# A change to a kernel

A Trainium2 kernel in raw Bass. Each change is traced through the code before it is run; then its result is given, and at the end why.

## The inputs

From the reference program:

~~~python
D_MODEL = 1024
BATCH = 1
SEQ = 256
DEPTH = 2
GRID_W = 64
CTX_LEN = 256
NORM_EPS = 1e-6
ROPE_BASE = 10000.0
DEEPNORM_ALPHA = (2.0 * DEPTH) ** 0.25
DEEPNORM_BETA = (8.0 * DEPTH) ** -0.25
MLA_HEADS = 8
MLA_Q_LORA = 256
MLA_KV_LORA = 128
MLA_NOPE = 64
MLA_ROPE = 32
MLA_V = 64
MLA_SCALE = (MLA_NOPE + MLA_ROPE) ** -0.5
DN_HEADS = 8
DN_HEAD_DIM = 64
DN_WIDTH = DN_HEADS * DN_HEAD_DIM
DN_CONV = 5
DN_CHUNK = 64
GQA_HEADS = 8
GQA_KV_HEADS = 2
GQA_GROUP = GQA_HEADS // GQA_KV_HEADS
GQA_HEAD_DIM = 64
GQA_SCALE = GQA_HEAD_DIM ** -0.5
WINDOW = 128
Q_BLOCK = 128
N_EXPERTS = 64
TOP_K = 8
N_GROUPS = 8
TOPK_GROUPS = 4
EXPERT_DIM = 256
SHARED_DIM = 256
ROUTED_SCALE = 2.5
EXPERT_BLOCK = 128
IN_SIZES = (MLA_Q_LORA, MLA_KV_LORA, MLA_ROPE,
            3 * DN_WIDTH, 2 * DN_HEADS, 2 * DN_HEADS, DN_WIDTH,
            GQA_HEADS * GQA_HEAD_DIM, GQA_KV_HEADS * GQA_HEAD_DIM, GQA_KV_HEADS * GQA_HEAD_DIM,
            3 * D_MODEL)
D_IN = sum(IN_SIZES)
~~~

The reference program's inputs, by name, type and shape:

~~~text
x: float32 [1, 256, 1024]
c: float32 [1, 1024]
ctx: float32 [1, 256, 1024]
c_ctx: float32 [1024]
w_ada: float32 [2, 1024, 6144]
b_ada: float32 [2, 6144]
w_in: float32 [2, 1024, 6336]
mla_q_norm: float32 [2, 256]
mla_kv_norm: float32 [2, 128]
w_uq: float32 [2, 256, 768]
w_ukv: float32 [2, 128, 1024]
dn_conv: float32 [2, 5, 1536]
dn_a_log: float32 [2, 2, 8]
dn_dt_bias: float32 [2, 2, 8]
dn_norm: float32 [2, 64]
gqa_sink: float32 [2, 8]
w_o_mla: float32 [2, 512, 1024]
w_o_dn: float32 [2, 512, 1024]
w_o_gqa: float32 [2, 512, 1024]
w_out: float32 [2, 1024, 1024]
ln1_g: float32 [2, 1024]
ln1_b: float32 [2, 1024]
w_router: float32 [2, 1024, 64]
router_bias: float32 [2, 64]
w_exp_gate: float32 [2, 64, 1024, 256]
w_exp_up: float32 [2, 64, 1024, 256]
w_exp_down: float32 [2, 64, 256, 1024]
w_sh_gate: float32 [2, 1024, 256]
w_sh_up: float32 [2, 1024, 256]
w_sh_down: float32 [2, 256, 1024]
ln2_g: float32 [2, 1024]
ln2_b: float32 [2, 1024]
~~~

## The kernel

This version passes the check below. Parts that the changes do not touch are left out, as marked.

~~~python
from contextlib import ExitStack
import numpy as np
import concourse.bass as bass
from concourse import mybir
F32 = mybir.dt.float32
I32 = mybir.dt.int32
ALU = mybir.AluOpType
ACT = mybir.ActivationFunctionType
AX = mybir.AxisListType
P = 128
D = 1024
KT = D // P
DEPTH = 2
SEG = 256
T = 2 * SEG
NT = T // P
# ... lines 17 to 20 left out
H = 8
# ... lines 22 to 28 left out
CH = 64
DW = H * HD
NE, TOPK, NG, TOPG = 64, 8, 8, 4
FE = 256
ROUTED_SCALE = 2.5
CAP = 64
SLOTS = 4
TURNS = (32, 24)
NBASE = TURNS[0] * 2 + 2
AFTER_A = 1 << 17
FAR = 1 << 14
# ... lines 40 to 45 left out
def constants():
# ... lines 47 to 73 left out
        for f, nm in ((np.cos, "cos"), (np.sin, "sin")):
# ... lines 75 to 81 left out
    parts["iota"] = np.tile(i[None, :], (P, 1))
# ... lines 83 to 94 left out
class Chain:
    def __init__(self, eng, sem):
        self.eng, self.sem, self.n = eng, sem, 0
    def add(self, ins):
        ins.then_inc(self.sem, 1)
        self.n += 1
    def sync(self):
        self.eng.wait_ge(self.sem, self.n)
    def run(self, ins):
        self.add(ins)
        self.sync()
def trunk(nc, a, out, depth=DEPTH):
    with ExitStack() as ctx:
# ... lines 108 to 111 left out
        def sem(name):
            if name not in taken:
                taken[name] = shared[len(taken)]
            return taken[name]
        def own_sem(name):
            return ctx.enter_context(nc.semaphore(name))
        X = sb("X", [P, NT, D])
# ... lines 119 to 126 left out
        NPAIR = sb("NPAIR", [1, 1], I32)
# ... lines 128 to 131 left out
        PS = ctx.enter_context(nc.psum_tensor("PS", [P, 8, 512], F32))
# ... lines 133 to 136 left out
        def cst(name):
            o, n = CAT[name]
            return CB[:, o:o + n]
        ident = cst("ident")
        def ar(off, *dims):
            n = int(np.prod(dims))
            v = AR[:, off:off + n]
            if len(dims) == 1:
                return v
            names = "abcde"[:len(dims)]
            return v.rearrange(f"p ({' '.join(names)}) -> p {' '.join(names)}", **{c: k for c, k in zip(names[1:], dims[1:])})
# ... lines 148 to 154 left out
        s_bar = own_sem("s_bar")
        s_act = own_sem("s_act_chain")
        s_dve = own_sem("s_dve_chain")
        s_pool = own_sem("s_pool_chain")
        s_const = own_sem("s_const")
        s_slot = [own_sem(f"s_slot{i}") for i in range(3)]
        s_wfree = own_sem("s_wfree")
# ... lines 162 to 200 left out
        def slot(key, off=0, *dims):
            base = RING[:, where[key] % 3, off:off + int(np.prod(dims))]
            return base.rearrange("p (k n) -> p k n", k=dims[0])
        def landed(pe, key):
            n = where[key]
            pe.wait_ge(s_slot[n % 3], ready[n])
        phases = []
# ... lines 208 to 213 stand in the diff
            for k in range(KT):
                for q in range(4):
                    m = e.matmul(PS[32 * q:32 * q + 32, b, off:off + P], CS[:, k, :], w[:, k, q * P:(q + 1) * P], start=k == 0, stop=k == KT - 1)
            return m
        def ada_bias(e, l, i, row, s):
            n = row.shape[1]
            for q in range(4):
# ... lines 221 to 249 left out
        def stage_start():
            s_c, s_ct, s_cs, s_b, s_ps, s_ev, s_rt, s_mt, s_tp, s_te, s_ted = (
                sem(f"s_u0_{x}") for x in ("c", "ct", "cs", "b", "ps", "ev", "rt", "mt", "tp", "te", "ted"))
            s_id, s_x = sem("s_u0_id"), [sem(f"s_u0_x{t}") for t in range(NT)]
# ... lines 254 to 256 left out
            def act(e, ch):
                e.dma_start(cr[0:KT], a["c_ctx"].rearrange("(k p) -> k p", p=P)).then_inc(s_c, 16)
                e.dma_start(cr[KT:2 * KT], a["c"][0].rearrange("(k p) -> k p", p=P)).then_inc(s_c, 16)
                e.wait_ge(s_ct, 1)
                e.activation(CS.rearrange("p k (r g) -> p k r g", g=2), PS[:, 7, 0:2 * KT].rearrange("p (o g k) -> p k o g", o=1, g=2).broadcast_to([P, KT, 16, 2]), ACT.Silu).then_inc(s_cs, 1)
# ... lines 262 to 269 left out
            def pe(e):
# ... lines 271 to 281 left out
                e.transpose(PS[:, 7, 0:2 * KT], cr, ident[0:2 * KT, 0:2 * KT]).then_inc(s_ct, 1)
                e.wait_ge(s_cs, 1)
                for i, chunk in enumerate(ADA_FIRST):
# ... lines 285 to 292 left out
                    e.sem_inc(s_wfree, 1)
# ... lines 294 to 299 left out
            def dve(e, ch):
                e.wait_ge(s_b, 64)
# ... lines 302 to 315 left out
        def stage_z(l, t0):
            s_ps, s_ea, s_ed = (sem(f"s_z_{x}") for x in ("ps", "ea", "ed"))
            s_te, s_ted = sem("s_u0_te"), sem("s_u0_ted")
# ... lines 319 to 333 left out
            def pe(e):
                for i, (c, t, dst, n) in enumerate(items):
# ... lines 336 to 345 left out
                    if i + 1 == len(items) or items[i + 1][0] != c:
                        e.wait_ge(s_ps, i + 1)
                        e.sem_inc(s_wfree, 1)
# ... lines 349 to 359 left out
        O_MLA, O_GQA, _ = OT
# ... lines 361 to 365 left out
        def stage_mla(l, t0):
            s_g, s_ms, s_rt, s_cn, s_tp, s_te, s_pj, s_pe_, s_rq, s_kk, s_hp, s_he = (
                sem(f"s_ml_{x}") for x in ("g", "ms", "rt", "cn", "tp", "te", "pj", "ev", "rq", "kk", "hp", "he"))
            gain = sm(0, 384)
            ss, rt = sm(384, 8), sm(392, 8)
# ... lines 371 to 377 left out
            def act(e, ch):
# ... lines 379 to 381 left out
                e.activation(rt, ss, ACT.Sqrt).then_inc(s_rt, 1)
                for t in range(NT):
                    e.wait_ge(s_tp, t + 1)
                    lo = 0 if t >= t0 else 2
                    e.activation(cT[:, lo:3, t * P:(t + 1) * P],
                                 PS[:, t % 2, lo * P:384].rearrange("p (k q) -> p k q", q=P), ACT.Copy).then_inc(s_te, 1)
                for i, (kind, t) in enumerate(jobs):
                    o = tile[:, i % 2, :].rearrange("p (h n) -> p h n", h=H)
                    if i >= 2:
                        e.wait_ge(s_hp, 2 * (i - 1))
                    for g in range(2):
                        e.wait_ge(s_pj, 2 * i + g + 1)
                        b = PS[:, 2 + g, :]
                        if kind == "q":
                            e.activation(o[:, 4 * g:4 * g + 4, :], b[:, 0:384].rearrange("p (h n) -> p h n", h=4), ACT.Copy).then_inc(s_pe_, 1)
# ... lines 397 to 512 left out
        def stage_attend(l, gqa, t0):
            nm = f"s_at{int(gqa)}_"
            s_sc, s_mx, s_ex, s_es, s_p, s_t, s_pt, s_pv, s_o = (sem(nm + x) for x in ("sc", "mx", "ex", "es", "p", "t", "pt", "pv", "o"))
# ... lines 516 to 519 left out
            nmx, rs, es, rr, ds = (sm(16 + 8 * i, 8) for i in range(5))
# ... lines 521 to 534 left out
            def pe(e):
                def scores(s):
                    t, hp = steps[s]
# ... lines 538 to 565 left out
                def values(s):
                    t, hp = steps[s]
# ... lines 568 to 599 left out
            def act(e, ch):
                for s in range(n + late + 1):
# ... lines 602 to 622 left out
                    if p >= 0:
                        t, hp = steps[p]
                        e.wait_ge(s_pv, 2 * p + 2)
                        e.activation(dst[:, hp, t * P:(t + 1) * P], PS[:, 6, 0:P], ACT.Copy).then_inc(s_o, 1)
            def sp(e):
# ... lines 628 to 630 left out
            def sp_after(e):
                if l == 0 and gqa:
                    e.wait_ge(s_ae, len(ADA_LATER))
                    for part in parts:
                        ada_store(e, *part, s_ab)
                    e.wait_ge(s_ab, 96 * len(parts))
            def dve(e, ch):
# ... lines 638 to 640 left out
                for s in range(n + lag):
                    if s < n:
                        t, hp = steps[s]
# ... lines 644 to 700 left out
        def stage_dn_prep(l, t0):
            nm = f"s_dp_"
            s_w, s_zp, s_xc, s_cv, s_sl, s_tp, s_te, s_cw, s_ab, s_sq, s_ss, s_rt, s_sc, s_nrm, s_nrp, s_qp, s_qe, s_g, s_gp, s_ga, s_gb, s_gz, s_rv, s_bg, s_dz, s_m, s_cd, s_df, s_e = (
# ... lines 704 to 711 left out
            rt, ss = sm(640, NT, 16), sm(912, NT, 16)
# ... lines 713 to 925 left out
            def pool(e, ch):
                e.wait_ge(s_zp, 4)
                e.wait_ge(s_g, 2)
                tri = cst("tri").rearrange("p (a b n) -> p a b n", a=1, b=1).broadcast_to([P, 2, 4, CH])
                for u in range(2):
                    m = e.tensor_tensor(DD[:, :, u], per_parity(g2[:, u, 0]), tri, ALU.mult)
                m.then_inc(s_m, 1)
                eye = cst("eye").rearrange("p (o a w) -> p o a w", o=1, w=2)
                ch.run(e.tensor_copy(odd(W0), eye[:, :, :, 1].broadcast_to([P, 2 * H, CH // 2])))
                e.wait_ge(s_bg, 1)
                for to, of in ((begs, beg), (egcs, egc)):
                    for d in range(2):
                        ch.run(e.tensor_copy(to[half(0), :, d], of[half(0), d]))
                        ch.run(e.tensor_copy(to[half(1), :, d], of[half(1), 1 - d]))
                e.wait_ge(s_dz, 1)
                for u in range(2):
                    e.wait_ge(s_e, u + 1)
                    ch.add(e.tensor_tensor(A0[:, :, u], DD[:, :, u], per_parity(beta[:, u, 0]), ALU.mult))
                ch.sync()
                first = cst("nlvl0").rearrange("p (o n) -> p o n", o=1).broadcast_to([P, 2 * H, CH // 2])
                e.tensor_tensor(even(W0), even(A0), first, ALU.mult)
                e.wait_ge(s_sc, 1)
                for t in range(2, NT):
                    qk = DT[:, t, 0:D].rearrange("p (h n) -> p h n", n=HD)
                    e.tensor_tensor(qk, qk, ss[:, t, :].rearrange("p (h o) -> p h o", o=1).broadcast_to([P, 16, HD]), ALU.mult).then_inc(s_nrp, 1)
# ... lines 951 to 955 left out
        def stage_dn_scan(l, t0):
            nm = f"s_ds_"
# ... lines 958 to 980 left out
            TT = spare(1024, 2, 2, 4, CH)
# ... lines 982 to 1001 left out
            def first(v, s):
# ... lines 1003 to 1024 left out
            def pe(e):
# ... lines 1026 to 1074 left out
                def level_y(s, v, g):
                    e.wait_ge(s_xm[g], 5 * s + v)
                    e.wait_ge(s_tc[g], 5 * s + v)
                    W = W0 if v == 1 else TT
# ... lines 1079 to 1083 left out
                def k_s(s, k):
                    step = 2 * s + k
                    e.wait_ge(s_S, 1 + 2 * step)
                    done = step - 2 * outs[0]
# ... lines 1088 to 1170 left out
            def act(e, ch):
# ... lines 1172 to 1188 left out
                def other_half(s, v):
                    for g in range(2):
# ... lines 1191 to 1196 left out
                        W = W0 if v == 1 else TT
# ... lines 1198 to 1391 left out
        def stage_dn_out(l, t0):
            s_nw, s_sum, s_sq, s_ss, s_rt, s_z, s_o, s_tp, s_te = (sem(f"s_do_{x}") for x in ("nw", "sum", "sq", "ss", "rt", "z", "o", "tp", "te"))
            nw = sm(576, HD)
            ss, rt = sm(640, NT, H), sm(672, NT, H)
# ... lines 1396 to 1398 left out
            tiles = range(t0, NT)
            nt = len(tiles)
            def act(e, ch):
# ... lines 1402 to 1409 left out
                for i, t in enumerate(tiles):
                    e.wait_ge(s_tp, i + 1)
                    e.activation(O_DN[:, :, t * P:(t + 1) * P], PS[:, 4 + i % 2, :].rearrange("p (j q) -> p j q", j=4), ACT.Copy).then_inc(s_te, 1)
# ... lines 1413 to 1444 left out
        def ln_stats(e, ch, t, i, s_var):
            st, mv = sm(0, 2, 6), sm(16 + 4 * i, 2)
# ... lines 1447 to 1461 left out
        def stage_merge(l, t0):
            nm = f"s_mg_"
            s_gp, s_sg, s_op, s_tm, s_mt, s_ld, s_yp, s_ye, s_var, s_std, s_nx, s_next, s_t1, s_u, s_tp, s_te = (
                sem(nm + x) for x in ("gp", "sg", "op", "tm", "mt", "ld", "yp", "ye", "var", "std", "nx", "next", "t1", "u", "tp", "te"))
            s_ud = [sem(f"{nm}ud{i}") for i in range(2)]
# ... lines 1467 to 1474 left out
            tiles = range(t0, NT)
            nt = len(tiles)
            src = (O_MLA, O_DN, O_GQA)
            def pe(e):
                for b in range(3):
                    for mt in range(KT):
# ... lines 1481 to 1484 left out
                        if i >= 2:
                            e.wait_ge(s_sg, i - 1)
                        for k in range(KT):
                            m = e.matmul(PS[:, i % 2, n0:T], w[:, k, (mt % 4) * P:(mt % 4 + 1) * P], UT[:, k, n0:T], start=k == 0, stop=k == KT - 1)
                        m.then_inc(s_gp, 1)
                        if mt % 4 == 3:
                            e.wait_ge(s_gp, i + 1)
                            e.sem_inc(s_wfree, 1)
# ... lines 1493 to 1503 left out
                    e.sem_inc(s_wfree, 1)
# ... lines 1505 to 1507 left out
                for ti in range(nt + 1):
                    if ti < nt:
                        t = tiles[ti]
                        for c in range(2):
# ... lines 1512 to 1514 left out
                            if i >= 4:
                                e.wait_ge(s_ye, i - 3)
                            for k in range(KT):
                                m = e.matmul(PS[:, 4 + i % 4, :], MT[:, k, t * P:(t + 1) * P], w[c][:, k, :], start=k == 0, stop=k == KT - 1)
                            m.then_inc(s_yp, 1)
                    if ti == nt:
                        e.wait_ge(s_yp, 2 * nt)
                        e.sem_inc(s_wfree, 1)
                        e.sem_inc(s_wfree, 1)
# ... lines 1524 to 1533 left out
            def act(e, ch):
# ... lines 1535 to 1537 left out
                for i in range(3 * KT):
                    e.wait_ge(s_gp, i + 1)
                    if i >= KT:
                        e.wait_ge(s_tm, i - KT + 1)
                    e.activation(SGb[:, i % KT, n0:T], PS[:, i % 2, n0:T], ACT.Sigmoid).then_inc(s_sg, 1)
                e.wait_ge(s_op, 3 * KT)
                modulation(e, l, (3, 4), mb, s_next, range(t0 // 2, 2))
                for i, t in enumerate(tiles):
# ... lines 1546 to 1548 left out
                    for g in range(2):
                        e.wait_ge(s_tp, 2 * i + g + 1)
                        e.activation(UT[:, 4 * g:4 * g + 4, t * P:(t + 1) * P],
                                     PS[:, (2 * i + g) % 4, :].rearrange("p (k q) -> p k q", k=4), ACT.Copy).then_inc(s_te, 1)
                for q in range(2):
                    e.wait_ge(s_ud[q], 8 * nt)
            def dve(e, ch):
                for i in range(3 * KT):
                    mt = i % KT
                    e.wait_ge(s_op, i + 1)
                    e.wait_ge(s_sg, i + 1)
# ... lines 1560 to 1562 left out
                    e.tensor_tensor(o, SGb[:, mt, n0:T], PS[:, 2 + i % 2, n0:T], ALU.mult).then_inc(s_tm, 1)
                e.wait_ge(s_ld, 64 if t0 == 0 else 48)
                e.wait_ge(s_next, 64 if t0 == 0 else 32)
                for ti, t in enumerate(tiles):
                    for c in range(2):
                        i = 2 * ti + c
                        e.wait_ge(s_yp, i + 1)
                        o = slice(c * 512, (c + 1) * 512)
                        e.tensor_tensor(ty[:, i % 2, :], PS[:, 4 + i % 4, :], GM[:, t // 2, 0, o], ALU.mult).then_inc(s_ye, 1)
                        e.wait_ge(s_ye, i + 1)
# ... lines 1573 to 1577 left out
                    e.wait_ge(s_t1, ti + 1)
                    if ti >= 2:
                        e.wait_ge(s_tp, 2 * (ti - 1))
                        e.wait_ge(s_ud[ti % 2], 16 * (ti // 2))
                    e.tensor_tensor(u[:, ti % 2, :], tmp[:, ti % 2, :], mb[:, t // 2, 0, :], ALU.add).then_inc(s_u, 1)
            def pool(e, ch):
                for i in range(KT, 3 * KT):
                    e.wait_ge(s_tm, i + 1)
                    if i >= 2 * KT:
                        e.wait_ge(s_mt, i - 2 * KT + 1)
                    mt = i % KT
                    e.tensor_tensor(MT[:, mt, n0:T], MT[:, mt, n0:T], TM[:, i % 2, n0:T], ALU.add).then_inc(s_mt, 1)
            return dict(act=act, pe=pe, dve=dve, pool=pool)
        FS = ar(0, NT, D)
        R0 = 4096
        DEST = ar(R0, NT, NE)
        RV = ar(R0 + 256, NT, NE)
        WK = sm(1000, TOPK, NT)
        M0 = R0 + 512
        XG = ar(M0, 2, 512)
# ... lines 1598 to 1605 stand in the diff
            SC, SEL, MK, W, EQ, CUM, RM, TMP = (ar(Q0 + 256 * i, NT, NE) for i in range(8))
            PR = ar(Q0 + 2048, NT, NG, NG)
            PE_ = ar(Q0 + 2304, NT, NG, NG)
            M8 = ar(Q0 + 2560, NT, NG, 8)
            BIAS = ar(Q0 + 2816, NE)
            CNT, NBK, CB_, T64 = (ar(Q0 + 2880 + 64 * i, NE) for i in range(4))
            HS = ar(Q0 + 3200, 2, FE)
            SGs = ar(Q0 + 3712, 2, FE)
            HTs = ar(Q0 + 4224, 2, 2, P)
            GS, RK, GMK = (sm(128 + 32 * i, NT, NG) for i in range(3))
            V8, NGT, SUM = sm(224, NT, 8), sm(256, NT), sm(260, NT)
            n64 = sm(264, 1)
            be, over, v1, v2, CATOT = (sm(268 + i, 1) for i in range(5))
            NA, CA = (ar(Q0 + 4736 + 64 * i, NE) for i in range(2))
            PLA, PLB = (ar(Q0 + 4864 + 80 * i, NBASE) for i in range(2))
            def tb(v, n):
                return v.rearrange("p (o n) -> p o n", o=1).broadcast_to([P, nt, n])
            def act(e, ch):
                e.dma_start(BIAS, a["router_bias"][l:l + 1, :].broadcast_to([P, NE])).then_inc(s_b, 16)
                e.wait_ge(s_lg, 1)
                e.activation(SC[:, t0:NT], PS[:, 0, t0 * NE:NT * NE].rearrange("p (t n) -> p t n", t=nt), ACT.Sigmoid).then_inc(s_sc, 1)
                for i in range(nt):
                    e.wait_ge(s_gp, i + 1)
                    e.activation(SGs[:, i % 2], PS[:, 2 + i % 2, 0:FE], ACT.Silu).then_inc(s_sg, 1)
                    e.wait_ge(s_hp, i + 1)
                    e.activation(HTs[:, i % 2], PS[:, 4, 0:256].rearrange("p (k q) -> p k q", k=2), ACT.Copy).then_inc(s_he, 1)
# ... lines 1632 to 1644 stand in the diff
                    for k in range(KT):
                        m = e.matmul(PS[:, 0, t * NE:(t + 1) * NE], UT[:, k, t * P:(t + 1) * P], w[:, k, :], start=k == 0, stop=k == KT - 1)
                m.then_inc(s_lg, 1)
                e.wait_ge(s_lg, 1)
                e.sem_inc(s_wfree, 1)
                landed(e, ("shgu", l))
                landed(e, ("shd", l))
                wg, wu = slot(("shgu", l), 0, KT, FE), slot(("shgu", l), KT * FE, KT, FE)
                wd = slot(("shd", l), 0, 2, D)
                for i in range(nt + 1):
                    if i < nt:
                        t = t0 + i
                        if i >= 2:
                            e.wait_ge(s_h, i - 1)
                        for half, ww in ((0, wg), (1, wu)):
# ... lines 1660 to 1665 stand in the diff
                        if j >= 1:
                            e.wait_ge(s_he, j)
# ... lines 1668 to 1681 stand in the diff
                                e.wait_ge(s_ye, 2 * j + c - 1)
                            for k in range(2):
                                m = e.matmul(PS[:, 6 + c, :], HTs[:, j % 2, k, :], wd[:, k, c * 512:(c + 1) * 512], start=k == 0, stop=k == 1)
# ... lines 1685 to 1697 stand in the diff
                for t in tiles:
                    for g in range(NG):
# ... lines 1700 to 1707 stand in the diff
                ch.add(e.tensor_tensor(PR[:, R], gj, gi, ALU.is_gt))
                ch.run(e.tensor_tensor(PE_[:, R], gj, gi, ALU.is_equal))
                ch.run(e.tensor_tensor(PE_[:, R], PE_[:, R], low, ALU.mult))
                ch.run(e.tensor_tensor(PR[:, R], PR[:, R], PE_[:, R], ALU.add))
                ch.run(e.tensor_reduce(RK[:, R], PR[:, R], AX.X, ALU.add))
                ch.run(e.tensor_scalar(GMK[:, R], RK[:, R], float(TOPG), None, ALU.is_lt))
                ch.run(e.tensor_scalar(RK[:, R], GMK[:, R], 1.0, -MASKED, ALU.subtract, ALU.mult))
                def grp(v):
# ... lines 1716 to 1725 left out
                ch.run(e.tensor_reduce(NGT[:, R], MK[:, R], AX.X, ALU.add))
                ch.run(e.tensor_scalar(NGT[:, R], NGT[:, R], -1.0, float(TOPK), ALU.mult, ALU.add))
                ones = cst("ones")[:, 0:NE]
                for t in tiles:
                    ch.add(e.tensor_tensor_scan(CUM[:, t, :], ones, EQ[:, t, :], 0.0, ALU.mult, ALU.add))
                ch.sync()
                ch.run(e.tensor_tensor(CUM[:, R], CUM[:, R], NGT[:, R].rearrange("p (t o) -> p t o", o=1).broadcast_to([P, nt, NE]), ALU.is_le))
# ... lines 1733 to 1773 stand in the diff
                    ch.run(e.tensor_scalar(NA, CNT, float(CAP), None, ALU.is_gt))
                    for m in range(2, T // (2 * CAP) + 1):
                        ch.run(e.scalar_tensor_tensor(out=NA, in0=CNT, scalar=float((2 * m - 1) * CAP), in1=NA, op0=ALU.is_gt, op1=ALU.add))
                    ch.run(e.scalar_tensor_tensor(out=NBK, in0=NA, scalar=-2.0, in1=NBK, op0=ALU.mult, op1=ALU.add))
                    ch.add(e.tensor_tensor_scan(CA, ones, NA, 0.0, ALU.mult, ALU.add))
                    ch.run(e.tensor_tensor_scan(CB_, ones, NBK, 0.0, ALU.mult, ALU.add))
                    ch.run(e.tensor_copy(CATOT, CA[:, NE - 1:NE]))
# ... lines 1781 to 1783 left out
                    ch.run(e.tensor_scalar(T64[:, 0:TURNS[t0 > 0]], cst("iota")[:, 0:TURNS[t0 > 0]], be, None, ALU.is_lt))
                    ch.run(e.tensor_reduce(n64, T64[:, 0:TURNS[t0 > 0]], AX.X, ALU.add))
                    ch.run(e.scalar_tensor_tensor(out=over, in0=n64, scalar=2.0, in1=CA[:, NE - 1:NE], op0=ALU.mult, op1=ALU.subtract))
                    ch.run(e.tensor_scalar(T64, CB_, cst("rowid"), None, ALU.is_le))
                    ch.run(e.tensor_reduce(be, T64, AX.X, ALU.add))
                    ch.add(e.tensor_scalar(BEI[:, 1:2], be, float(NE - 1), None, ALU.min))
                    ch.run(e.tensor_tensor(v1, cst("rowid"), over, ALU.add))
                    ch.run(e.tensor_scalar(T64, CB_, v1, None, ALU.is_le))
                    ch.run(e.tensor_reduce(v2, T64, AX.X, ALU.add))
                    ch.run(e.tensor_scalar(T64, CA, cst("rowid"), None, ALU.is_le))
                    ch.run(e.tensor_reduce(v1, T64, AX.X, ALU.add))
                    ch.run(e.tensor_tensor(v2, v2, v1, ALU.subtract))
# ... lines 1796 to 1801 stand in the diff
                    ch.add(e.tensor_tensor(CA, CA, NA, ALU.subtract))
                    ch.run(e.tensor_scalar(NA, NA, 2.0 * CAP, None, ALU.mult))
                    ch.run(e.tensor_scalar(CA, CA, 2.0 * CAP, 1.0, ALU.mult, ALU.add))
                    ch.add(e.tensor_tensor(DEST[:, R], pos, tb(CA, NE), ALU.add))
                    ch.run(e.tensor_tensor(TMP[:, R], pos, tb(NA, NE), ALU.is_ge))
                    ch.run(e.tensor_tensor(TMP[:, R], TMP[:, R], tb(T64, NE), ALU.mult))
                    ch.run(e.tensor_tensor(DEST[:, R], DEST[:, R], TMP[:, R], ALU.add))
# ... lines 1809 to 1812 left out
                    ch.add(e.tensor_scalar(places[:, :, 0], tb_, 2.0 * CAP, None, ALU.mult))
                    ch.add(e.tensor_scalar(places[:, :, 1], tb_, 2.0 * CAP, float(CAP), ALU.mult, ALU.add))
                    ch.add(e.tensor_scalar(PLB, tb_, -float(CAP), be, ALU.mult, ALU.add))
                    ch.run(e.tensor_scalar(PLA, tb_, CATOT, None, ALU.is_ge))
                    ch.run(e.tensor_tensor(PLB, PLB, PLA, ALU.mult))
                    ch.run(e.tensor_tensor(places[:, :, 0], places[:, :, 0], PLB, ALU.add))
                    ch.run(e.scalar_tensor_tensor(out=places[:, :, 1], in0=PLA, scalar=-float(8 * AFTER_A), in1=places[:, :, 1], op0=ALU.mult, op1=ALU.add))
# ... lines 1820 to 1828 stand in the diff
            return (2, 1, 2, 1) if t0 == 0 else (1, 1, 1, 1)
        def stage_experts(l, t0):
# ... lines 1831 to 1837 stand in the diff
            SGL = ar(M0 + 2560, 2, FE)[half(1)]
            HT = ar(M0 + 3072, 2, 2, CAP)
            YB = ar(M0 + 3328, 2, 512)
            OH = ar(M0 + 4352, NT, CAP)
            ROWS = ar(M0 + 4608, 2, 2, CAP)
            DC = ar(M0 + 4864, NT)
            RC = ar(M0 + 4868, NT)
            LAST = ar(M0 + 4872, 1)
            W = expert_slots()
            per_slot = blocks_of_slots(t0)
# ... lines 1848 to 1856 left out
            def gather(e, b):
                q, col = b % 2, b % nb
                e.indirect_dma_start(out=XG[:, q, :], out_offset=None, in_=u_d.rearrange("t (h n) -> (t h) n", h=2),
                                     in_offset=bass.IndirectOffsetOnAxis(ap=IXG[:, col:col + 1], axis=0),
                                     bounds_check=2 * T - 1, oob_is_err=False).then_inc(s("xg", q), 16)
            def scatter(e, q):
                e.indirect_dma_start(out=y_d.rearrange("t (h n) -> (t h) n", h=2), out_offset=bass.IndirectOffsetOnAxis(ap=IXS[:, q:q + 1], axis=0),
                                     in_=YB[:, q, :], in_offset=None,
                                     bounds_check=2 * TOPK * T - 1, oob_is_err=False).then_inc(s("sc", q), 16)
            def pool(e, ch):
                e.wait_ge(s_own, 4)
                for q in range(2):
                    scatter(e, q)
                for b in range(3):
                    e.wait_ge(s("ixd", b % 2), upto(0, b))
                    if b == 2:
                        e.wait_ge(s("tr", 0), 1)
                    gather(e, b)
                with e.Fori(0, pairs(e)) as i:
                    for b in range(nb + 1):
                        if b < nb:
                            e.wait_ge(s("ixd", 1 - b % 2), upto(i, b + 3))
                            e.sem_inc(s_tick, 1)
                            gather(e, b + 3)
                        if b:
                            e.wait_ge(s("ye", 1 - b % 2), upto(i, b - 1, 2))
                            e.sem_inc(s_tick, 1)
                            scatter(e, 1 - b % 2)
# ... lines 1885 to 1893 left out
            def rows_of_slots(e, q):
                e.matmul(PS[:, 7, CAP:CAP + 1], ROWS[used, q], cst("first32")[used], start=True, stop=True).then_inc(s("ixp", q), 1)
            def down(e, i, b):
                q, sl = b % 2, slot_of[b]
                e.wait_ge(s("hte", q), upto(i, b))
                e.wait_ge(s("ye", q), upto(i, b))
# ... lines 1900 to 1904 left out
            def pe(e):
# ... lines 1906 to 1919 left out
                with e.Fori(0, pairs(e)) as i:
                    for b in range(nb):
                        q, sl = b % 2, slot_of[b]
                        e.wait_ge(s("xt", q), upto(i, b))
                        if b == 0 or slot_of[b - 1] != sl:
                            e.wait_ge(s("wl", sl), i * 48 + 48)
# ... lines 1926 to 1948 left out
            def act(e, ch):
                def turned_rows(q):
                    e.activation(XT[:, q], PS[:, q, :].rearrange("p (k n) -> p k n", k=4), ACT.Copy).then_inc(s("xt", q), 1)
                def both_halves(q):
                    e.activation(ROWS[used, q], PS[used, 7, 0:CAP].rearrange("p (o n) -> p o n", o=1).broadcast_to([32 * len(tiles), 2, CAP]), ACT.Copy).then_inc(s("re", q), 1)
# ... lines 1954 to 1960 left out
                with e.Fori(0, pairs(e)) as i:
                    for b in range(nb):
# ... lines 1963 to 1965 left out
                        e.activation(SGL[:, q, :], PS[half(0), 2 + q, 0:FE], ACT.Silu).then_inc(s("sg", q), 1)
# ... lines 1967 to 1974 left out
                        e.activation(HT[:, q], PS[:, 4, 0:P].rearrange("p (k n) -> p k n", k=2), ACT.Copy).then_inc(s("hte", q), 1)
                n = pairs(e)
                for q in range(2):
                    e.wait_ge(s("xg", q), upto(n, 2 - q) * 16)
                    ch.run(e.activation(LAST, ident[:, 0:1], ACT.Copy))
                    e.wait_ge(s("sc", q), upto(n, 0) * 16)
                    ch.run(e.activation(LAST, ident[:, 0:1], ACT.Copy))
            def dve(e, ch):
                def one_hot(q, blk, sl, turn, own, used=None):
# ... lines 1984 to 1986 left out
                    e.tensor_tensor(DC[:, t0:NT].rearrange("p (t o) -> p t o", o=1), DEST[:, t0:NT, bass.ds(x, 1)],
                                    base[:, bass.ds(blk, 1)].rearrange("p (t o) -> p t o", o=1).broadcast_to([P, len(tiles), 1]), ALU.subtract).then_inc(s_own, 1)
                    e.tensor_copy(RC[:, t0:NT].rearrange("p (t o) -> p t o", o=1), RV[:, t0:NT, bass.ds(x, 1)]).then_inc(s_own, 1)
# ... lines 1990 to 1993 left out
                def indices(b, own):
                    q, col = b % 2, b % nb
                    e.tensor_scalar(IXV[:, col:col + 1], PS[:, 7, CAP:CAP + 1], cst("halfid"), None, ALU.add).then_inc(s_own, 1)
                    e.wait_ge(s_own, own + 1)
                    e.tensor_scalar(IXG[:, col:col + 1], IXV[:, col:col + 1], 2 * FAR | (2 * T - 1), None, ALU.bitwise_and).then_inc(s("ixd", q), 1)
                def results(i, b, own):
                    q = b % 2
                    e.wait_ge(s("y", q), upto(i, b, nb // 2 + 1))
                    e.wait_ge(s("sc", q), upto(i, b) * 16)
                    e.tensor_copy(IXS[:, q:q + 1], IXV[:, b:b + 1]).then_inc(s_own, 1)
                    e.wait_ge(s_own, own + 1)
                    e.tensor_copy(YB[:, q, :], PS[:, 5 + q, :]).then_inc(s("ye", q), 1)
                for q in range(2):
                    for x in ("h", "ye"):
                        e.sem_inc(s(x, q), 1)
                    e.memset(IXS[:, q:q + 1], 2 * FAR).then_inc(s_own, 1)
# ... lines 2010 to 2014 left out
                with e.Fori(0, pairs(e)) as i:
                    for b in range(nb):
# ... lines 2017 to 2019 left out
                        e.wait_ge(s("sg", q), upto(i, b))
                        e.wait_ge(s("ht", q), upto(i, b))
                        e.tensor_tensor(HB[:, q, :], SGL[:, q, :], PS[half(1), 2 + q, 0:FE], ALU.mult).then_inc(s("h", q), 1)
                        own = own + 2
                        if b:
                            results(i, b - 1, own)
                            own = own + 1
                        e.wait_ge(s("ixp", 1 - q), upto(i, b + 3))
# ... lines 2028 to 2049 stand in the diff
            s_ld, s_dg, s_sm, s_dn, s_ad, s_var, s_std, s_x, s_tp, s_te, s_ted, s_out = (
                sem(nm + x) for x in ("ld", "dg", "sm", "dn", "ad", "var", "std", "x", "tp", "te", "ted", "out"))
            NB, KB = 8, 2
            per = TOPK // KB
            s_yr = [sem(f"{nm}yr{i}") for i in range(NB)]
            YR = ar(M0, NB, KB, D)
            GM = ar(M0 + NB * KB * D, 2, 1, D)
            LNB = ar(M0 + NB * KB * D + 2 * D, 2, D)
            DG = ar(M0 + NB * KB * D + 4 * D, 2, TOPK - KB - 1, P)
            tiles = range(t0, NT)
            nt = len(tiles)
# ... lines 2061 to 2065 left out
            def sp(e):
                for i, t in enumerate(tiles):
                    for j in range(per):
# ... lines 2069 to 2074 left out
                        e.dma_start(YR[:, n % NB], y_d.rearrange("(k t) d -> t k d", k=TOPK)[t * P:(t + 1) * P, KB * j:KB * (j + 1), :]).then_inc(s_yr[n % NB], 16)
            def act(e, ch):
# ... lines 2077 to 2086 left out
                for i, t in enumerate(tiles):
# ... lines 2088 to 2097 left out
                    else:
                        e.wait_ge(s_x, i + 1)
                        e.dma_start(out[0, (t - 2) * P:(t - 1) * P, :], X[:, t, :]).then_inc(s_out, 16)
                if not more:
                    e.wait_ge(s_out, 16 * nt)
# ... lines 2103 to 2126 left out
            def dve(e, ch):
                def first(i):
                    t = tiles[i]
                    for k in range(KV):
# ... lines 2131 to 2134 left out
                        e.scalar_tensor_tensor(out=FS[:, t, :], in0=YR[:, (i * per + k // KB) % NB, k % KB, :], scalar=WK[:, k, t:t + 1], in1=FS[:, t, :], op0=ALU.mult, op1=ALU.add).then_inc(s_dn, 1)
# ... lines 2136 to 2155 left out
                if more:
                    e.wait_ge(s_tp, 2 * nt)
# ... lines 2158 to 2175 left out
        last_of = {l: n for n, l in moe_after.items()}
# ... lines 2177 to 2183 left out
        def send(sp, upto):
            nonlocal sent
            for n in range(sent, upto):
                if n >= 3:
                    sp.wait_ge(s_wfree, n - 2)
                for off, src, k, w in plan[n]:
                    dst = RING[:, n % 3, off:off + k * w].rearrange("p (k n) -> p k n", k=k)
                    sp.dma_start(dst, src).then_inc(s_slot[n % 3], 16)
# ... lines 2192 to 2199 left out
        def run_sync(sp, n):
            nonlocal ended
            if n == 0:
                sp.dma_start(CB[:, 0:P], a["const"][:, 0:P]).then_inc(first_loads["ident"], 16)
                send(sp, 3)
                for i in range(4):
                    sp.dma_start(X[:, i, :], (a["ctx"][0], a["x"][0])[i // 2][(i % 2) * P:(i % 2 + 1) * P, :]).then_inc(first_loads["x"][i], 16)
            for name, st in phases[n]:
                if name in stage_of_experts:
                    load_experts(sp, stage_of_experts[name], last_of[stage_of_experts[name]])
                else:
                    if "sp" in st:
# ... lines 2212 to 2218 stand in the diff
                if name == "z0":
                    sp.wait_ge(s_const, 16)
                if name[:-1] != "u":
                    barrier(sp, "sp")
        for n in range(len(phases)):
            if n:
                nc.all_engine_barrier(sems_to_clear=range(shared[0].num, shared[-1].num + 1))
# ... lines 2226 to 2262 left out
~~~

## The check

Each version is built for the chip and then run in the instruction-level simulator with its race detector on. The run must end, and the outputs must be finite and agree with the reference within bounds. A version can fail by a data race, a semaphore race, a deadlock, NaN or inf, wrong values, a read of memory that it has not written, or a refusal by the build. The simulator fills memory that was never written with NaN and refuses most reads of bytes that still belong to an earlier tile.

## Change 1, to the kernel above

~~~diff
--- before.py
+++ after.py
@@ -208,6 +208,7 @@
         MOE = ("oh", "rp", "re", "ixp", "ixd", "tr", "xt", "gu", "sg", "h", "ht", "hte", "y", "ye")
         moe_dma = [{k: [own_sem(f"s_moe{l}_{k}{q}") for q in range(2)] for k in ("xg", "sc")} for l in range(depth)]
         moe = {}
+        ahead_wl = [own_sem(f"s_ahead_wl{i}") for i in range(SLOTS)]
         CS = sm(704, KT, 32)
         def ada_product(e, chunk, b, off):
             w = slot(("ada", *chunk), 0, KT, 512)
@@ -1598,8 +1599,8 @@
         BASE = ar(M0 + 7300, NBASE * 3)
         def stage_route(l, t0):
             nm = f"s_ro_"
-            s_b, s_lg, s_sc, s_m, s_ct, s_ti, s_be, s_gp, s_sg, s_h, s_hp, s_he, s_yp, s_ye, s_cs = (
-                sem(nm + x) for x in ("b", "lg", "sc", "m", "ct", "ti", "be", "gp", "sg", "h", "hp", "he", "yp", "ye", "cs"))
+            s_b, s_lg, s_sc, s_m, s_ct, s_bi, s_be, s_gp, s_sg, s_h, s_hp, s_he, s_yp, s_ye = (
+                sem(nm + x) for x in ("b", "lg", "sc", "m", "ct", "bi", "be", "gp", "sg", "h", "hp", "he", "yp", "ye"))
             tiles = range(t0, NT)
             nt = len(tiles)
             Q0 = M0 + 2048
@@ -1632,13 +1633,28 @@
                     for c in range(2):
                         e.wait_ge(s_yp, 2 * i + c + 1)
                         e.activation(FS[:, t0 + i, c * 512:(c + 1) * 512], PS[:, 6 + c, :], ACT.Copy).then_inc(s_ye, 1)
-                e.wait_ge(s_ti, 1)
+            def sp_after(e):
+                e.wait_ge(s_bi, 1)
                 nl = 2 if t0 == 0 else 1
                 e.dma_start(blk_d[0:nl * P].rearrange("(p c) o -> p (c o)", c=nl), BEI[:, 0:nl]).then_inc(s_be, 16)
                 e.wait_ge(s_be, 16)
                 e.dma_start(EXPERT[:, 0:nl * P], blk_d[0:nl * P].rearrange("p o -> o p")).then_inc(s_be, 16)
                 e.wait_ge(s_be, 32)
+            def pool(e, ch):
+                for i in range(nt):
+                    e.wait_ge(s_sg, i + 1)
+                    if i >= 2:
+                        e.wait_ge(s_hp, i - 1)
+                    e.tensor_tensor(HS[:, i % 2], SGs[:, i % 2], PS[:, 2 + i % 2, FE:2 * FE], ALU.mult).then_inc(s_h, 1)
             def pe(e):
+                def counts():
+                    e.wait_ge(s_m, 1)
+                    for t in tiles:
+                        for t2 in range(t0, t + 1):
+                            m = e.matmul(PS[:, 1, t * NE:(t + 1) * NE], cst("ones" if t2 < t else "before"), MK[:, t2, :], start=t2 == t0, stop=t2 == t)
+                    for t in tiles:
+                        m = e.matmul(PS[:, 1, 256:256 + NE], cst("ones"), MK[:, t, :], start=t == t0, stop=t == NT - 1)
+                    m.then_inc(s_ct, 1)
                 landed(e, ("router", l))
                 w = slot(("router", l), 0, KT, NE)
                 for t in tiles:
@@ -1660,6 +1676,8 @@
                             for k in range(KT):
                                 m = e.matmul(PS[:, 2 + i % 2, half * FE:(half + 1) * FE], UT[:, k, t * P:(t + 1) * P], ww[:, k, :], start=k == 0, stop=k == KT - 1)
                         m.then_inc(s_gp, 1)
+                    if i == 1:
+                        counts()
                     if i >= 1:
                         j = i - 1
                         e.wait_ge(s_h, j + 1)
@@ -1668,14 +1686,6 @@
                         for k in range(2):
                             m = e.transpose(PS[:, 4, k * P:(k + 1) * P], HS[:, j % 2, k * P:(k + 1) * P], ident)
                         m.then_inc(s_hp, 1)
-                        if j == nt - 1:
-                            e.wait_ge(s_m, 1)
-                            for t in tiles:
-                                for t2 in range(t0, t + 1):
-                                    m = e.matmul(PS[:, 1, t * NE:(t + 1) * NE], cst("ones" if t2 < t else "before"), MK[:, t2, :], start=t2 == t0, stop=t2 == t)
-                            for t in tiles:
-                                m = e.matmul(PS[:, 1, 256:256 + NE], cst("ones"), MK[:, t, :], start=t == t0, stop=t == NT - 1)
-                            m.then_inc(s_ct, 1)
                         e.wait_ge(s_he, j + 1)
                         for c in range(2):
                             if j >= 1:
@@ -1685,13 +1695,9 @@
                             m.then_inc(s_yp, 1)
                 e.wait_ge(s_yp, 2 * nt)
                 e.sem_inc(s_wfree, 2)
-            def shared_hidden(e, i):
-                e.wait_ge(s_sg, i + 1)
-                if i >= 2:
-                    e.wait_ge(s_hp, i - 1)
-                e.tensor_tensor(HS[:, i % 2], SGs[:, i % 2], PS[:, 2 + i % 2, FE:2 * FE], ALU.mult).then_inc(s_h, 1)
             def dve(e, ch):
                 R = slice(t0, NT)
+                ch.run(e.memset(XG, 0.0))
                 e.wait_ge(s_b, 16)
                 e.wait_ge(s_sc, 1)
                 ch.run(e.tensor_tensor(SEL[:, R], SC[:, R], tb(BIAS, NE), ALU.add))
@@ -1700,8 +1706,6 @@
                         ch.add(e.max(M8[:, t, g, :], SEL[:, t, g * 8:(g + 1) * 8]))
                 ch.sync()
                 ch.run(e.tensor_tensor(GS[:, R], M8[:, R, :, 0], M8[:, R, :, 1], ALU.add))
-                if 0 < nt:
-                    shared_hidden(e, 0)
                 gj = GS[:, R].rearrange("p t (o j) -> p t o j", o=1).broadcast_to([P, nt, NG, NG])
                 gi = GS[:, R].rearrange("p t (i o) -> p t i o", o=1).broadcast_to([P, nt, NG, NG])
                 low = cst("glow").rearrange("p (o i j) -> p o i j", o=1, i=NG).broadcast_to([P, nt, NG, NG])
@@ -1733,41 +1737,36 @@
                 ch.run(e.tensor_tensor(EQ[:, R], EQ[:, R], CUM[:, R], ALU.mult))
                 ch.run(e.tensor_tensor(MK[:, R], MK[:, R], EQ[:, R], ALU.add))
                 e.sem_inc(s_m, 1)
-                if 1 < nt:
-                    shared_hidden(e, 1)
                 ch.run(e.tensor_tensor(W[:, R], SC[:, R], MK[:, R], ALU.mult))
                 ch.run(e.tensor_reduce(SUM[:, R], W[:, R], AX.X, ALU.add))
                 ch.run(e.reciprocal(NGT[:, R], SUM[:, R]))
                 ch.run(e.tensor_tensor(W[:, R], W[:, R], NGT[:, R].rearrange("p (t o) -> p t o", o=1).broadcast_to([P, nt, NE]), ALU.mult))
                 ch.run(e.tensor_scalar(W[:, R], W[:, R], ROUTED_SCALE, None, ALU.mult))
-                for t in tiles:
-                    ch.add(e.tensor_tensor_scan(RM[:, t, :], ones, MK[:, t, :], 0.0, ALU.mult, ALU.add))
-                ch.sync()
-                ch.run(e.tensor_tensor(RM[:, R], RM[:, R], MK[:, R], ALU.mult))
-                if 2 < nt:
-                    shared_hidden(e, 2)
-                for k in range(TOPK):
-                    ch.run(e.scalar_tensor_tensor(out=TMP[:, R], in0=RM[:, R], scalar=float(k + 1), in1=W[:, R], op0=ALU.is_equal, op1=ALU.mult))
-                    ch.run(e.tensor_reduce(WK[:, k, R], TMP[:, R], AX.X, ALU.add))
-                if 3 < nt:
-                    shared_hidden(e, 3)
-                ch.run(e.tensor_scalar(RV[:, R], RM[:, R], 2.0 * T, -2.0 * (T + FAR), ALU.mult, ALU.add))
-                ch.run(e.tensor_tensor(RV[:, R], RV[:, R], cst("tokid")[:, R].rearrange("p (t o) -> p t o", o=1).broadcast_to([P, nt, NE]), ALU.add))
                 e.wait_ge(s_ct, 1)
                 ch.run(e.tensor_copy(CNT, PS[:, 1, 256:256 + NE]))
-                ch.run(e.tensor_scalar(NBK, CNT, 0.0, None, ALU.is_gt))
-                for b in range(1, nt * P // CAP):
+                first = 1 if t0 else 0
+                ch.run(e.tensor_scalar(NBK, CNT, float(first * CAP), None, ALU.is_gt))
+                for b in range(first + 1, nt * P // CAP):
                     ch.run(e.scalar_tensor_tensor(out=NBK, in0=CNT, scalar=float(b * CAP), in1=NBK, op0=ALU.is_gt, op1=ALU.add))
                 pos = PS[:, 1, t0 * NE:NT * NE].rearrange("p (t n) -> p t n", t=nt)
                 if t0:
-                    ch.run(e.tensor_tensor_scan(CB_, ones, NBK, 0.0, ALU.mult, ALU.add))
+                    ch.add(e.tensor_tensor_scan(CB_, ones, NBK, 0.0, ALU.mult, ALU.add))
+                    ch.add(e.tensor_scalar(CA, cst("iota")[:, 0:NE], float(CAP), 1.0, ALU.mult, ALU.add))
+                    ch.run(e.tensor_scalar(TMP[:, R], pos, float(CAP), None, ALU.is_ge))
+                    ch.add(e.tensor_tensor(DEST[:, R], pos, tb(CA, NE), ALU.add))
                     ch.run(e.tensor_tensor(T64, CB_, NBK, ALU.subtract))
-                    ch.run(e.tensor_scalar(T64, T64, float(CAP), 1.0, ALU.mult, ALU.add))
-                    ch.run(e.tensor_tensor(DEST[:, R], pos, tb(T64, NE), ALU.add))
-                    ch.run(e.tensor_scalar(T64, CB_, cst("rowid"), None, ALU.is_le))
+                    ch.run(e.tensor_scalar(T64, T64, float(CAP), float((NE - 1) * CAP), ALU.mult, ALU.add))
+                    ch.run(e.scalar_tensor_tensor(out=T64, in0=cst("iota")[:, 0:NE], scalar=-float(CAP), in1=T64, op0=ALU.mult, op1=ALU.add))
+                    ch.run(e.tensor_tensor(TMP[:, R], TMP[:, R], tb(T64, NE), ALU.mult))
+                    ch.add(e.tensor_tensor(DEST[:, R], DEST[:, R], TMP[:, R], ALU.add))
+                    ch.add(e.tensor_scalar(v2, cst("rowid"), float(NE), cst("rowid"), ALU.is_lt, ALU.mult))
+                    ch.run(e.tensor_scalar(v1, cst("rowid"), -float(NE), None, ALU.add))
+                    ch.run(e.tensor_scalar(T64, CB_, v1, None, ALU.is_le))
                     ch.run(e.tensor_reduce(be, T64, AX.X, ALU.add))
+                    ch.run(e.tensor_tensor(be, be, v2, ALU.add))
                     ch.run(e.tensor_scalar(BEI[:, 0:1], be, float(NE - 1), None, ALU.min))
-                    ch.run(e.tensor_scalar(be, CB_[:, NE - 1:NE], 1.0 / SLOTS, None, ALU.mult))
+                    e.sem_inc(s_bi, 1)
+                    ch.run(e.tensor_scalar(be, CB_[:, NE - 1:NE], 1.0 / SLOTS, float(NE // SLOTS), ALU.mult, ALU.add))
                     ch.run(e.tensor_scalar(CNT[:, 0:TURNS[t0 > 0]], cst("iota")[:, 0:TURNS[t0 > 0]], be, None, ALU.is_lt))
                     ch.run(e.tensor_reduce(n64, CNT[:, 0:TURNS[t0 > 0]], AX.X, ALU.add))
                 else:
@@ -1796,6 +1795,7 @@
                     ch.run(e.tensor_scalar(be, CA[:, NE - 1:NE], cst("rowid"), None, ALU.is_le))
                     ch.run(e.scalar_tensor_tensor(out=v1, in0=v2, scalar=be, in1=v1, op0=ALU.mult, op1=ALU.add))
                     ch.run(e.tensor_scalar(BEI[:, 0:1], v1, float(NE - 1), None, ALU.min))
+                    e.sem_inc(s_bi, 1)
                     ch.run(e.tensor_tensor(T64, CB_, NBK, ALU.subtract))
                     ch.run(e.tensor_scalar(T64, T64, float(CAP), float(AFTER_A), ALU.mult, ALU.add))
                     ch.run(e.scalar_tensor_tensor(out=T64, in0=CA, scalar=-2.0 * CAP, in1=T64, op0=ALU.mult, op1=ALU.add))
@@ -1820,9 +1820,16 @@
                 ch.run(e.tensor_tensor(DEST[:, R], DEST[:, R], MK[:, R], ALU.mult))
                 ch.run(e.tensor_scalar(DEST[:, R], DEST[:, R], 1.0, None, ALU.subtract))
                 ch.run(e.tensor_copy(NPAIR[:, :], n64[0:1]))
-                ch.run(e.memset(XG, 0.0))
-                e.sem_inc(s_ti, 1)
-            return dict(act=act, pe=pe, dve=dve)
+                for t in tiles:
+                    ch.add(e.tensor_tensor_scan(RM[:, t, :], ones, MK[:, t, :], 0.0, ALU.mult, ALU.add))
+                ch.sync()
+                ch.run(e.tensor_tensor(RM[:, R], RM[:, R], MK[:, R], ALU.mult))
+                for k in range(TOPK):
+                    ch.run(e.scalar_tensor_tensor(out=TMP[:, R], in0=RM[:, R], scalar=float(k + 1), in1=W[:, R], op0=ALU.is_equal, op1=ALU.mult))
+                    ch.run(e.tensor_reduce(WK[:, k, R], TMP[:, R], AX.X, ALU.add))
+                ch.run(e.tensor_scalar(RV[:, R], RM[:, R], 2.0 * T, -2.0 * (T + FAR), ALU.mult, ALU.add))
+                ch.run(e.tensor_tensor(RV[:, R], RV[:, R], cst("tokid")[:, R].rearrange("p (t o) -> p t o", o=1).broadcast_to([P, nt, NE]), ALU.add))
+            return dict(act=act, pe=pe, dve=dve, pool=pool, sp_after=sp_after)
         def expert_slots():
             return BIG[:, 27904 - 2 * 6144:27904 + 2 * 6144].rearrange("p (s n) -> p s n", s=SLOTS)
         def blocks_of_slots(t0):
@@ -1831,7 +1838,7 @@
             m_ = moe[l] = {k: [sem(f"s_moe_{k}{q}") for q in range(2)] for k in MOE} | moe_dma[l]
             s_own = sem("s_moe_own")
             s_tick = sem("s_moe_tick")
-            m_["wl"] = [sem(f"s_moe_wl{i}") for i in range(SLOTS)]
+            m_["wl"] = ahead_wl if t0 else [sem(f"s_moe_wl{i}") for i in range(SLOTS)]
             tiles = range(t0, NT)
             XT = ar(M0 + 1024, 2, 4, P)
             HB = ar(M0 + 2048, 2, FE)[half(1)]
@@ -2028,22 +2035,32 @@
                         indices(b + 3, own)
                     results(i, nb - 1, own + 1)
             return dict(act=act, pe=pe, dve=dve, pool=pool)
+        def load_expert(sp, l, sl, x, wl):
+            W = expert_slots()
+            for off, w in ((0, "w_exp_gate"), (2048, "w_exp_up")):
+                sp.dma_start(W[:, sl, off:off + 2048].rearrange("p (h n) -> p h n", h=2),
+                             a[w][l, x].rearrange("o (h p k) n -> p (o h) (k n)", h=2, k=4)).then_inc(wl, 16)
+            sp.dma_start(W[:, sl, 4096:6144], a["w_exp_down"][l, x].rearrange("o (p k) n -> p (o k n)", k=2)).then_inc(wl, 16)
+        def load_first_experts(sp, l, done, behind_two):
+            for sl in range(SLOTS):
+                if sl == 2:
+                    behind_two()
+                    sp.wait_ge(s_wfree, done)
+                load_expert(sp, l, sl, slice(sl, sl + 1), ahead_wl[sl])
         def load_experts(sp, l, done):
             m_ = moe[l]
-            W = expert_slots()
-            per_slot = blocks_of_slots(0 if l < DEPTH - 1 else 2)
+            ahead = l == DEPTH - 1
+            per_slot = blocks_of_slots(2 if ahead else 0)
             nb = sum(per_slot)
-            sp.wait_ge(s_wfree, done)
-            n = sp.value_load(NPAIR[0:1, 0:1], min_val=1, max_val=TURNS[l == DEPTH - 1])
-            with sp.Fori(0, n) as i:
+            if not ahead:
+                sp.wait_ge(s_wfree, done)
+            n = sp.value_load(NPAIR[0:1, 0:1], min_val=1, max_val=TURNS[ahead])
+            with sp.Fori(1 if ahead else 0, n) as i:
                 for sl in range(SLOTS):
                     x = sp.value_load(EXPERT[0:1, bass.ds(i * SLOTS + sl, 1)], min_val=0, max_val=NE - 1)
                     b = sum(per_slot[:sl + 1]) - 1
                     sp.wait_ge(m_["y"][b % 2], i * (nb // 2) + (b // 2 + 1))
-                    for off, w in ((0, "w_exp_gate"), (2048, "w_exp_up")):
-                        sp.dma_start(W[:, sl, off:off + 2048].rearrange("p (h n) -> p h n", h=2),
-                                     a[w][l, bass.ds(x, 1)].rearrange("o (h p k) n -> p (o h) (k n)", h=2, k=4)).then_inc(m_["wl"][sl], 16)
-                    sp.dma_start(W[:, sl, 4096:6144], a["w_exp_down"][l, bass.ds(x, 1)].rearrange("o (p k) n -> p (o k n)", k=2)).then_inc(m_["wl"][sl], 16)
+                    load_expert(sp, l, sl, bass.ds(x, 1), m_["wl"][sl])
         def stage_combine(l, t0):
             more = l < depth - 1
             nm = f"s_cb_"
@@ -2212,7 +2229,9 @@
                         st["sp"](sp)
                     ended += uses.get(name, uses.get(name[:-1], 0))
                     send(sp, min([ended + 3, len(plan)] + [b for b in moe_after if b >= ended and (b > ended or name[:-1] != "cb")]))
-                    if "sp_after" in st:
+                    if name == f"rt{DEPTH - 1}":
+                        load_first_experts(sp, DEPTH - 1, last_of[DEPTH - 1], lambda: st["sp_after"](sp))
+                    elif "sp_after" in st:
                         st["sp_after"](sp)
                 if name == "u0":
                     sp.dma_start(CB[:, P:], a["const"][:, P:]).then_inc(s_const, 16)
~~~

### Trace

1. The hunks in order.
 - Hunk 1 adds `ahead_wl`, SLOTS = 4 semaphores from `own_sem`, outside the cleared `shared` range.
 - Hunk 2 renames `s_ti` to `s_bi` and drops `s_cs` from the `s_ro_` names.
 - Hunk 3 moves the block-table DMAs (`blk_d`, `BEI`, `EXPERT`, `s_be`) from `act` to `sp_after`. It adds `pool`, which writes `HS` from `SGs` and PSUM banks 2 and 3, and it adds `counts()` to `pe`.
 - Hunks 4 and 5 call `counts()` at i == 1 (bank 1) and remove the old block at j == nt - 1.
 - Hunk 6 removes `shared_hidden` from the DVE side and moves `memset(XG, 0.0)` to the start of `dve`.
 - Hunks 7 and 8 remove the `shared_hidden` calls, move the RM/WK/RV work, and rewrite the t0 > 0 block table (`NBK`, `CB_`, `CA`, `TMP`, `T64`, `DEST`, `v1`, `v2`, `be`).
 - Hunk 9 adds `e.sem_inc(s_bi, 1)` in the t0 == 0 branch.
 - Hunk 10 puts the RM/WK/RV work last and returns `pool` and `sp_after`.
 - Hunks 11 and 12 use `ahead_wl` for `wl` when t0 > 0, add `load_expert` and `load_first_experts`, and start the weight loop at 1 for the last layer.
 - Hunk 13 has `run_sync` call `load_first_experts` at `rt1`.

2. `ahead_wl`: the last layer's `pe` waits `wl` for `i * 48 + 48`. `load_expert` makes three DMAs of 16 each, 48 in total. Trip 0 is preloaded by `load_first_experts` (48 per slot), trip i adds 48, and Fori starts at 1. At i = 1 the wait is 96 = 48 + 48, and at i = 23 it is 1152 = 24 * 48. The counts agree. The semaphores must outlive the barrier before the experts' phase, and `own_sem` keeps them out of `sems_to_clear=range(shared[0].num, shared[-1].num + 1)`. Only one layer uses them.

3. Removed names: `s_cs` has no use in the printed lines, and the two printed uses of `s_ti` both go. `s_bi` is raised once in each branch, after the chain-run write of `BEI[:, 0:1]`. For t0 == 0, `BEI[:, 1:2]` is added with `ch.add` and the following `ch.run` waits for the whole chain count, so it is complete before `sem_inc(s_bi, 1)`. The wait on `s_be` of 16 stands between the DRAM write and the DRAM read, as the Trainium skill's DMA page requires for a DMA that reads what another wrote. This closes.

4. The new `pool` entry. The line is `e.tensor_tensor(HS[:, i % 2], SGs[:, i % 2], PS[:, 2 + i % 2, FE:2 * FE], ALU.mult).then_inc(s_h, 1)`. Which engine is `e`? The stage dictionaries have the keys `act`, `pe`, `dve` and `pool`. The experts stage's `pool` issues `e.indirect_dma_start`, which belongs to the GpSimd queue, and the DVE work sits in `dve`. So `e` is GpSimd. The dispatch lines are left out, but the chain semaphore `s_pool_chain` and the indirect DMAs name this engine.

5. Where does the second input live? `PS = ctx.enter_context(nc.psum_tensor("PS", [P, 8, 512], F32))` is PSUM. `PS[:, 2 + i % 2, FE:2 * FE]` is columns 256 to 511 of bank 2 for i = 0 and of bank 3 for i = 1. The matmuls with `half` = 1 write them there, so this is the up projection read straight out of PSUM. The other operands, `HS` and `SGs`, are `ar(...)` views in SBUF.

6. Is the operand legal for the engine? The Trainium skill's PSUM page states that GpSimd has neither a read nor a write path to PSUM, and that any GpSimd op with a PSUM operand fails the compiler back end's verifier with "GPSIMD Instructions cannot access PSUM". The printed `pool` functions that pass, in `stage_dn_prep` and `stage_merge`, take only SBUF views, for example `DD`, `g2`, `W0`, `DT`, `MT`, `TM`. Their PSUM products are formed on DVE, for example `e.tensor_tensor(o, SGb[:, mt, n0:T], PS[:, 2 + i % 2, n0:T], ALU.mult)` in `merge`'s `dve`. Before the change the hidden product was also made on DVE, by `shared_hidden(e, i)` with the same expression. The instruction is emitted in both layers, 4 + 2 = 6 times, with static offsets and no condition around it. It is met at build, on every schedule.

7. Waits of the same move: `pool` waits `s_sg` at i + 1, which is Silu of the same bank after `s_gp`, and `s_hp` at i - 1 for reuse of `HS`. `pe` waits `s_h` at j + 1, and at i - 1 before bank reuse. For nt = 4 and i = 3, `s_h` must reach 2, and `pool` gives that after items 0 and 1. No cycle is seen here, so the order is sound apart from the engine.

8. `counts()` at i == 1: for nt = 4 it waits `s_m` after the gate/up matmuls of item 1. `dve` now raises `s_m` without waiting on items of `pe` other than the logits, so the wait can be met. For nt = 2, i == 1 is also inside the loop. The bank 1 groups are written one after another: column ranges t * 64 up to 256, then 256 to 320. Each group runs to its end before the next opens, so a later start does not disturb an open sum. This closes.

9. `memset(XG, 0.0)` at the start of `dve`: `XG = ar(M0, 2, 512)` covers M0 to M0 + 1024, while stage scratch starts at `Q0 = M0 + 2048`. `DEST`, `RV` and `FS` lie below M0. No printed access of the stage overlaps it.

10. The t0 > 0 table: the first NE blocks are experts in order, and the extra ones follow. `NBK` counts blocks beyond the first, since first = 1 and the loop is b = 2, 3 with nt * P / CAP = 4. For pos ≥ 64, `DEST` = pos + 64x + 1 + 64(CB_ - NBK) + 63 * 64 - 64x = pos + 1 + 64(63 + extra index), which at pos = 64 is 64(64 + extra index) + 1. That is the right block. `v2` is rowid where rowid < 64, and `be` adds the count of `CB_` ≤ rowid - 64, which is 0 for negative values. `be` for the turns is total/4 + 16, at most 24 by TURNS. The table is consistent.

11. Preloading: slots 0 and 1 are written before `s_wfree` reaches `done`, and slots 2 and 3 after it. Whether the lower half of `expert_slots()` overlaps tensors still alive depends on the layout of BIG and RING, whose lines are left out. That stays open, but it could only appear in the simulator, after a build.

12. Weighing. The placement of `PS[:, 2 + i % 2, FE:2 * FE]` as an input of a GpSimd `tensor_tensor` is certain and static, and it is met before anything runs. The open point of step 11 comes later and is only possible. The forecast is that the build refuses the kernel because of a PSUM operand on GpSimd.

Verdict before the run: the build refuses it (chance of passing: 3 in 100).

### Result

The version was refused by the build.

~~~text
ValueError: I-7408 (InstTensorTensor): ins[1], tensor 'PS', is in PSUM, which the Pool engine (nc.gpsimd) cannot read or write, and the compiler refuses it. Issue this instruction on nc.vector or nc.scalar, or give it a tensor in SBUF
  line 2249, in trunk: @block.gpsimd
  line 2251, in _: run_phase(pool, "pool", n)
  line 2214, in run_phase: st[which](e, chains[which]) if which in chains else st[which](e)
  line 1648, in pool: e.tensor_tensor(HS[:, i % 2], SGs[:, i % 2], PS[:, 2 + i % 2, FE:2 * FE], ALU.mult).then_inc(s_h, 1)
~~~

## Trying a fix

Step 6 found this: line 1648 in `pool` gives `ins[1]`, tensor 'PS', to the Pool engine's I-7408. To keep the product on Pool, `act` must copy the up half into SBUF. The printed gap at `M0 + 1024`, between `XG` and `Q0`, holds it.

~~~diff
--- before.py
+++ after.py
@@ -1613,4 +1613,5 @@
             HS = ar(Q0 + 3200, 2, FE)
             SGs = ar(Q0 + 3712, 2, FE)
+            UPs = ar(M0 + 1024, 2, FE)
             HTs = ar(Q0 + 4224, 2, 2, P)
             GS, RK, GMK = (sm(128 + 32 * i, NT, NG) for i in range(3))
@@ -1629,4 +1630,5 @@
                     e.wait_ge(s_gp, i + 1)
                     e.activation(SGs[:, i % 2], PS[:, 2 + i % 2, 0:FE], ACT.Silu).then_inc(s_sg, 1)
+                    e.activation(UPs[:, i % 2], PS[:, 2 + i % 2, FE:2 * FE], ACT.Copy).then_inc(s_sg, 1)
                     e.wait_ge(s_hp, i + 1)
                     e.activation(HTs[:, i % 2], PS[:, 4, 0:256].rearrange("p (k q) -> p k q", k=2), ACT.Copy).then_inc(s_he, 1)
@@ -1643,8 +1645,8 @@
             def pool(e, ch):
                 for i in range(nt):
-                    e.wait_ge(s_sg, i + 1)
+                    e.wait_ge(s_sg, 2 * i + 2)
                     if i >= 2:
                         e.wait_ge(s_hp, i - 1)
-                    e.tensor_tensor(HS[:, i % 2], SGs[:, i % 2], PS[:, 2 + i % 2, FE:2 * FE], ALU.mult).then_inc(s_h, 1)
+                    e.tensor_tensor(HS[:, i % 2], SGs[:, i % 2], UPs[:, i % 2], ALU.mult).then_inc(s_h, 1)
             def pe(e):
                 def counts():
~~~

All three Pool operands are now in SBUF. `s_sg` rises by two per item, so the wait for `2 * i + 2` covers both halves. The `s_h` wait in `pe` keeps bank and `UPs` reuse behind the product. `UPs` takes 512 of 1024 columns that no printed line of the stage uses. The larger remaining risk is the early weight load into `BIG`, whose layout is left out and which no run has reached yet. Chance of passing: 77 in 100.

The patched version passed the check.

The run confirms that no Pool operand in PSUM is left and that the check finds no second fault; the patched version was not run on a chip. The patch cures the fault and keeps the product on Pool, at the price of six ScalarE copies. "`act` must copy" is too strong: DVE can read PSUM too, but would take work back. `pe` still frees a bank only after the product, by `s_h`.

## Why change 1 failed

The deciding rule is that the Pool engine can neither read nor write PSUM, as the Trainium skill's PSUM page states; the place of the operand alone decides, whatever the waits. Before the change the same expression was legal, because `shared_hidden` issued it from `dve`, and VectorE may take one tensor input from PSUM.

On a chip. The build refuses this version, so no program exists and nothing reaches a chip.

The trace in hindsight. The forecast was right. Step 6 decided it, with steps 4 and 5 fixing the engine and the memory.

Step 4 inferred the dispatch from the dictionary keys, as those lines are left out; the traceback's `@block.gpsimd` confirms it. Step 2 assumed the phase boundary before the experts without a printed line. Step 11 left open whether the early weight loads overwrite live data. The patched version keeps those loads, as well as `counts()`, `sp_after` and the new block table, so the check found no second fault in them. The order argued in step 7 for the PSUM-reading form was not run.

To carry over. When a change moves an instruction onto the Pool engine, check the memory of every operand before its semaphores; if a PSUM input is first copied to SBUF, recheck who now frees the bank and who guards the new buffer.
